# A change to a kernel

A Trainium2 kernel in Tile for eight cores. Each change is traced through the code before it is run; then its result is given, and at the end why.

## The inputs

From the reference program:

~~~python
D_MODEL = 1024
BATCH = 1
SEQ = 512
DEPTH = 2
CHUNK = 64
N_META = 16
BLOCK_Q = 128
N_PAD = BLOCK_Q - N_META
N_MIXERS = 2
D_FF = 2816
RMS_EPS = 1e-6
NEG_INF = -1e30
DA_HEADS = 8
DA_HEAD_DIM = D_MODEL // DA_HEADS // 2
DA_V_DIM = 2 * DA_HEAD_DIM
DA_QK_WIDTH = DA_HEADS * 2 * DA_HEAD_DIM
DA_IN_WIDTH = 2 * DA_QK_WIDTH + DA_HEADS * DA_V_DIM
GLA_HEADS = 4
GLA_KEY_WIDTH = D_MODEL // 2
GLA_VAL_WIDTH = D_MODEL
GLA_DK = GLA_KEY_WIDTH // GLA_HEADS
GLA_DV = GLA_VAL_WIDTH // GLA_HEADS
GLA_GATE_RANK = 16
GLA_GATE_NORM = 16.0
GLA_IN_WIDTH = 2 * GLA_KEY_WIDTH + 2 * GLA_VAL_WIDTH + GLA_GATE_RANK
N_A = (DEPTH + 1) // 2
N_B = DEPTH // 2
kernel_name = "hybrid_diffattn_gla_macaron"
_drawn_inputs = setup_float32
def setup_float32(seed: int = 0) -> dict:
    key = jax.random.key(0)
    ks = jax.random.split(key, 24)
    nrm = lambda k, shape, fan_in: jax.random.normal(k, shape, jnp.float32) * fan_in ** -0.5
    gain = lambda k, shape: 1.0 + 0.02 * jax.random.normal(k, shape, jnp.float32)
    return {
        "x": jax.random.normal(ks[0], (BATCH, SEQ, D_MODEL), jnp.float32),
        "meta": jax.random.normal(ks[1], (N_META, D_MODEL), jnp.float32),
        "ffn1_norm": gain(ks[2], (DEPTH, D_MODEL)),
        "ffn1_w_in": nrm(ks[3], (DEPTH, D_MODEL, 2 * D_FF), D_MODEL),
        "ffn1_w_out": nrm(ks[4], (DEPTH, D_FF, D_MODEL), D_FF),
        "mix_norm": gain(ks[5], (DEPTH, D_MODEL)),
        "ffn2_norm": gain(ks[6], (DEPTH, D_MODEL)),
        "ffn2_w_in": nrm(ks[7], (DEPTH, D_MODEL, 2 * D_FF), D_MODEL),
        "ffn2_w_out": nrm(ks[8], (DEPTH, D_FF, D_MODEL), D_FF),
        "da_w_in": nrm(ks[9], (N_A, D_MODEL, DA_IN_WIDTH), D_MODEL),
        "da_lambda": 0.1 * jax.random.normal(ks[10], (N_A, 4, DA_HEAD_DIM), jnp.float32),
        "da_subln": gain(ks[11], (N_A, DA_V_DIM)),
        "da_w_out": nrm(ks[12], (N_A, DA_HEADS * DA_V_DIM, D_MODEL), DA_HEADS * DA_V_DIM),
        "gla_w_in": nrm(ks[13], (N_B, D_MODEL, GLA_IN_WIDTH), D_MODEL),
        "gla_w_gate2": nrm(ks[14], (N_B, GLA_GATE_RANK, GLA_KEY_WIDTH), GLA_GATE_RANK),
        "gla_b_gate2": 0.1 * jax.random.normal(ks[15], (N_B, GLA_KEY_WIDTH), jnp.float32),
        "gla_norm": gain(ks[16], (N_B, GLA_DV)),
        "gla_w_out": nrm(ks[17], (N_B, GLA_VAL_WIDTH, D_MODEL), GLA_VAL_WIDTH),
        "final_norm": gain(ks[18], (D_MODEL,)),
    }
def setup_float32(seed=0):
    import zlib
    import numpy as np
    out = dict(_drawn_inputs(seed))
    spreads = {}
    factors = {'ffn1_norm': 3.421,
     'ffn2_norm': 5.683,
     'da_subln': 3.152,
     'gla_b_gate2': 2.676,
     'gla_norm': 6.579,
     'final_norm': 2.907}
    for name, (base, spread) in spreads.items():
        noise = np.random.default_rng([zlib.crc32(name.encode()), seed]).standard_normal(out[name].shape)
        drawn = base * np.exp(spread * noise) if base else spread * noise
        out[name] = __import__('jax').numpy.asarray(drawn.astype(out[name].dtype))
    for name, factor in factors.items():
        out[name] = (out[name] * factor).astype(out[name].dtype)
    return out
def setup_inputs():
    return {k: jnp.asarray(v).astype(jnp.bfloat16) for k, v in setup_float32(0).items()}
~~~

## The kernel

This version passes the check below. Parts that the changes do not touch are left out, as marked.

~~~python
from concourse import mybir
import concourse.bass as bass
from concourse.masks import make_identity
BF = mybir.dt.bfloat16
F32 = mybir.dt.float32
ACT = mybir.ActivationFunctionType
ALU = mybir.AluOpType
AX = mybir.AxisListType
ENG = mybir.EngineType
GROUPS = [list(range(8))]
CORES = ("core_a", "core_b", "hbm")
EPS = 1e-6
D, NT, FF, HC = 1024, 8, 2816, 352
PIECES = [(0, 128, 2), (128, 128, 0), (256, 128, 0), (384, 128, 0)]
LAM_INIT = 0.2
def input_shard_spec():
    return {
        "ffn1_w_out": (None, CORES, None),
        "ffn2_w_out": (None, CORES, None),
        "da_w_out": (None, CORES, None),
        "gla_w_out": (None, CORES, None),
        "gla_w_gate2": (None, None, ("core_a", "core_b")),
        "gla_b_gate2": (None, ("core_a", "core_b")),
    }
class Kernel:
    def __init__(self, tc, ins, outs):
        self.tc, self.nc, self.ins, self.out = tc, tc.nc, ins, outs[0]
    def bank(self, cols=512, dt=F32):
        return self.ps.tile([128, cols], dt, name="bk", tag="bk")
    def constants_first(self):
        nc, c = self.nc, self.cp
        self.ident = c.tile([128, 128], BF, name="ident")
        make_identity(nc, self.ident[:])
        self.mhalf = c.tile([128, 1], F32, name="mhalf")
        nc.vector.memset(self.mhalf[:], -0.5)
        self.ones = c.tile([128, 128], BF, name="ones")
        nc.vector.memset(self.ones[:], 1.0)
    def constants(self):
        nc, c = self.nc, self.cp
        self.suf = c.tile([128, 128], BF, name="suf")
# ... lines 41 to 46 left out
        for nm, v in (("epsD", D * EPS), ("epsA", 128 * EPS), ("epsG", 256 * EPS)):
            t = c.tile([128, 1], F32, name=nm)
            nc.gpsimd.memset(t[:], v)
            setattr(self, nm, t)
        self.ind = c.tile([128, 2], BF, name="ind")
# ... lines 52 to 54 left out
        self.mq = c.tile([128, 128], BF, name="mq")
        nc.gpsimd.memset(self.mq[:], 0.0)
        self.mk = c.tile([128, 64], BF, name="mk")
# ... lines 58 to 61 left out
    def gains_first(self):
        nc, c = self.nc, self.cp
        self.grow1 = c.tile([16, 128], BF, name="grow1")
        nc.scalar.dma_start(out=self.grow1[:], in_=self.ins["ffn1_norm"].rearrange("l (k p) -> (l k) p", p=128))
        self.g = c.tile([128, 64], F32, name="gains")
        self.gi = {}
        for i, nm in enumerate(("ffn1_norm", "mix_norm", "ffn2_norm")):
            for l in range(2):
                self.gi[nm, l] = 16 * i + 8 * l
        self.gi["final", 0] = 48
    def gains_first_apply(self):
        nc = self.nc
        gp = self.bank(128, BF)
        nc.tensor.transpose(gp[:, 0:16], self.grow1[:], self.ident[0:16, 0:16])
        nc.vector.tensor_scalar(out=self.g[:, 0:16], in0=gp[:, 0:16], scalar1=32.0, scalar2=None, op0=ALU.mult)
    def gains(self):
        nc, c, ins = self.nc, self.cp, self.ins
        pid = self.pid
        self.grow2 = rows = c.tile([48, 128], BF, name="grow2")
        nc.vector.memset(rows[:], 0.0)
        view = lambda a: a.rearrange("l (k p) -> (l k) p", p=128)
        nc.sync.dma_start(out=rows[0:16, :], in_=view(ins["mix_norm"]))
        nc.sync.dma_start(out=rows[16:32, :], in_=view(ins["ffn2_norm"]))
        nc.sync.dma_start(out=rows[32:40, :], in_=ins["final_norm"].rearrange("(k p) -> k p", p=128))
        nc.sync.dma_start(out=rows[40:41, :], in_=ins["da_subln"][0:1, :])
        gview = ins["gla_norm"][0:1, :]
        nc.sync.dma_start(out=rows[41:42, :], in_=gview[:, bass.ds((pid % 2) * 128, 128)])
        self.lp = c.tile([128, 4, 64], BF, name="lp")
        nc.sync.dma_start(out=self.lp[:], in_=ins["da_lambda"][0].partition_broadcast(128))
    def gains_apply(self):
        nc = self.nc
        gp = self.bank(128, BF)
        nc.tensor.transpose(gp[:, 0:48], self.grow2[:], self.ident[0:48, 0:48])
        for dst, a, b, v in (
            (16, 0, 40, 32.0),
            (56, 40, 41, (1.0 - LAM_INIT) * 128.0**0.5),
            (57, 41, 42, 16.0),
        ):
            nc.vector.tensor_scalar(out=self.g[:, dst : dst + b - a], in0=gp[:, a:b], scalar1=v, scalar2=None, op0=ALU.mult)
        self.g_sub, self.g_gla = self.g[:, 56:57], self.g[:, 57:58]
    def lam(self):
        nc, c, lp = self.nc, self.cp, self.lp
        pr = c.tile([128, 2, 64], F32, name="lpr")
        nc.vector.tensor_tensor(out=pr[:], in0=lp[:, 0::2, :], in1=lp[:, 1::2, :], op=ALU.mult)
        s = c.tile([128, 2], F32, name="lsum")
        nc.vector.tensor_reduce(out=s[:], in_=pr[:], axis=AX.X, op=ALU.add)
        e = c.tile([128, 2], F32, name="lexp")
        nc.scalar.activation(e[:], s[:], ACT.Exp)
        self.lamt = c.tile([128, 1], F32, name="lamt")
        nc.vector.tensor_tensor(out=self.lamt[:], in0=e[:, 0:1], in1=e[:, 1:2], op=ALU.subtract)
        nc.vector.tensor_scalar(out=self.lamt[:], in0=self.lamt[:], scalar1=LAM_INIT, scalar2=None, op0=ALU.add)
        self.lamc = c.tile([32, 1], F32, name="lamc")
        nc.vector.tensor_scalar(out=self.lamc[:], in0=self.lamt[0:32, :], scalar1=-1.0, scalar2=None, op0=ALU.mult)
        nc.vector.memset(self.lamc[0:16, :], 1.0)
    def weights(self):
        w, ins, pid = self.wp, self.ins, self.pid
        self.wi, self.wo, self.loads = {}, {}, []
        add = lambda dst, src: self.loads.append((dst, src))
        def ffn(nm, l):
            wi = w.tile([128, 8, 2, HC], BF, name=f"{nm}wi{l}")
            src = ins[nm + "_w_in"][l].rearrange("(k p) (t h) -> p k t h", p=128, t=2)
            for t in range(2):
                for kk in (0, 4):
                    add(wi[:, kk : kk + 4, t, :], src[:, kk : kk + 4, t, bass.ds(pid * HC, HC)])
            wo = w.tile([128, 3, D], BF, name=f"{nm}wo{l}")
            so = ins[nm + "_w_out"][l]
            add(wo[:, 0:2, :], so[0:256, :].rearrange("(k p) d -> p k d", p=128))
            add(wo[0:96, 2, :], so[256:352, :])
            self.wi[nm, l], self.wo[nm, l] = wi, wo
        ffn("ffn1", 0)
        self.daw = w.tile([128, 8, 3, 128], BF, name="daw")
        src = ins["da_w_in"][0].rearrange("(k p) (t h) -> p k t h", p=128, t=3)
        for t in range(3):
            add(self.daw[:, :, t, :], src[:, :, t, bass.ds(pid * 128, 128)])
        self.dawo = w.tile([128, D], BF, name="dawo")
# ... lines 137 to 139 left out
        self.gw = gw = w.tile([128, 8, 640 + 16], BF, name="glaw")
        src = ins["gla_w_in"][0].rearrange("(k p) h -> p k h", p=128)
        head, own, oth = pid // 2, pid, pid + 1 - (pid % 2) * 2
        for at, n, frm in (
            (0, 128, 2048 + own * 128),
            (128, 128, head * 128),
            (256, 128, 512 + head * 128),
            (384, 128, 1024 + own * 128),
            (512, 128, 1024 + oth * 128),
# ... lines 149 to 151 left out
        self.gwo = w.tile([128, D], BF, name="glawo")
        add(self.gwo[:], ins["gla_w_out"][0])
        self.wg = w.tile([17, 128], BF, name="wg2")
        add(self.wg[0:16, :], ins["gla_w_gate2"][0])
        add(self.wg[16:17, :], ins["gla_b_gate2"][0:1, :])
        ffn("ffn2", 1)
    def load(self, n, gate=True):
        nc = self.nc
        for dst, src in self.loads[:n]:
            if gate and dst.shape[0] > 1:
                at = dst
                while len(at.shape) > 2:
                    at = at[:, 0]
                nc.vector.memset(at[:, 0:1], 0.0)
            nc.sync.dma_start(out=dst, in_=src)
        del self.loads[:n]
    def load_x(self, p, eng):
        x0, nx, m = PIECES[p]
        t = self.io.tile([128, D], BF, name=f"xt{p}", tag=f"xt{p}", offset=2048 * p)
        eng.dma_start(out=t[:], in_=self.ins["x"][0, x0 : x0 + nx, :])
        self.xt.append(t)
        if p == 0:
            self.xm = self.io.tile([16, D], BF, name="xm", tag="xm", offset=8192)
            eng.dma_start(out=self.xm[:], in_=self.ins["meta"][:, :])
    def load_own(self):
        nc = self.nc
        self.xin = []
        for i, (x0, nx, m) in enumerate(PIECES):
            w = nx // 8
            t = self.io.tile([m + w, D], BF, name=f"xin{i}", tag=f"xin{i}", offset=10240 + 2048 * i)
            if m:
                nc.sync.dma_start(out=t[0:m, :], in_=self.ins["meta"][bass.ds(self.pid * m, m), :])
            nc.sync.dma_start(out=t[m : m + w, :], in_=self.ins["x"][0, bass.ds(self.pid * w + x0, w), :])
            self.xin.append(t)
    def start(self, p):
        nc = self.nc
        x0, nx, m = PIECES[p]
        n = self.w[p]
        gi = self.gi["ffn1_norm", 0]
        hn = self.hp.tile([128, 8, 8, n], BF, name="hn", tag=f"hn{p}")
        parts = [(self.xt[p], 128, m, 16)] + ([(self.xm, 16, 0, m)] if m else [])
        todo = []
        for i, (xt, rows, at, cnt) in enumerate(parts):
            xs = self.io.tile([128, D], BF, name="xs", tag=f"xs{i}{p % 2}", offset=18432 + 2048 * (2 if i else p % 2))
            v = self.sp.tile([128, 2], F32, name="xv", tag=f"xv{i}")
            nc.scalar.activation(xs[0:rows, :], xt[0:rows, :], ACT.Square, accum_out=v[0:rows, 0:1])
            nc.vector.tensor_scalar(out=v[0:rows, 0:1], in0=v[0:rows, 0:1], scalar1=D * EPS, scalar2=None, op0=ALU.add)
            nc.gpsimd.tensor_tensor(out=v[0:rows, 1:2], in0=v[0:rows, 0:1], in1=self.mhalf[0:rows, 0:1], op=ALU.pow)
            nc.vector.tensor_scalar(out=xs[0:rows, :], in0=xt[0:rows, :], scalar1=v[0:rows, 1:2], scalar2=None, op0=ALU.mult)
            todo.append((xs, rows, at, cnt))
        yield
        for xs, rows, at, cnt in todo:
            pt = self.bank(1024, BF)
            for k in range(8):
                nc.tensor.transpose(pt[:, k * rows : (k + 1) * rows], xs[0:rows, k * 128 : (k + 1) * 128], self.ident[0:rows, 0:rows])
            ptv = pt[:, 0 : 8 * rows].rearrange("p (k r f) -> p r k f", k=8, r=8)
            gb = self.g[:, gi : gi + 4].unsqueeze(1).unsqueeze(3).broadcast_to([128, 8, 4, cnt])
            nc.vector.tensor_tensor(out=hn[:, :, 0:4, at : at + cnt], in0=ptv[:, :, 0:4, :], in1=gb, op=ALU.mult)
            for k in range(4, 8):
                nc.scalar.activation(hn[:, :, k, at : at + cnt], ptv[:, :, k, :], ACT.Copy, scale=self.g[:, gi + k : gi + k + 1])
        self.hn[p] = hn
    def own(self, p):
        nc = self.nc
        n = self.w[p]
        pt = self.bank(8 * n, BF)
        for k in range(8):
            nc.tensor.transpose(pt[:, k * n : (k + 1) * n], self.xin[p][:, k * 128 : (k + 1) * 128], self.ident[0:n, 0:n])
        nc.vector.tensor_copy(self.h[p][:], pt[:, 0 : 8 * n].rearrange("p (k n) -> p k n", k=8))
    def rsqrt(self, x, out, t, eps_tile, eps):
# ... lines 221 to 226 left out
        v = self.sp.tile([128, t.shape[-1]], F32, name="nv", tag="nv")
        u = self.sp.tile([128, t.shape[-1]], F32, name="nu", tag="nu")
# ... lines 229 to 232 left out
        for i in range(2):
            nc.vector.scalar_tensor_tensor(out=u[:], in0=t, scalar=-0.5, in1=t, op0=ALU.mult, op1=ALU.mult)
            nc.vector.tensor_tensor(out=u[:], in0=u[:], in1=v[:], op=ALU.mult)
            nc.vector.scalar_tensor_tensor(out=out if i else t, in0=u[:], scalar=1.5, in1=t, op0=ALU.add, op1=ALU.mult)
    def gather(self, p, hs):
        tc, n = self.tc, self.w[p]
        every = self.hp.tile([128, 8, 8, n], BF, name="hn", tag=f"hn{p}")
        with tc.collective(replica_groups=GROUPS, shared_outs=[every[:]], sems=1, stream="ag") as cc:
            (s,) = cc.sems
            inc = cc.remote_dma_broadcast_einops(every[:], hs[:], remote_sem=s, repeat="R p k f -> S p R k f")
            cc.wait_inc(s, inc, acquire=[every[:]])
        self.hn[p] = every
    def reduce(self, p, y):
        tc, n = self.tc, self.w[p]
        d = self.hp.tile([128, 8, n], BF, name="d", tag=f"d{p}")
        with tc.collective(replica_groups=GROUPS, shared_outs=[d[:]], shared_ins=[y[:]], sems=1, stream="rs") as cc:
            (s,) = cc.sems
            inc = cc.remote_dma_broadcast_einops(d[:], y[:], remote_sem=s, reduce="R p S k f -> S p k f", op=ALU.add)
            cc.wait_inc(s, inc, acquire=[d[:]], acquire_for_writing=[y[:]])
        return d
    def post(self, p, y, coef, gi, last):
        nc, n = self.nc, self.w[p]
        d = self.reduce(p, y)
        yield 4.3
        h = self.h[p]
        nc.vector.scalar_tensor_tensor(out=h[:], in0=d[:], scalar=coef, in1=h[:], op0=ALU.mult, op1=ALU.add)
        sq = self.sp.tile([128, 8, n], BF, name="sq", tag="sq")
        nc.scalar.activation(sq[:], h[:], ACT.Square)
        hg = self.sp.tile([128, 8, n], F32, name="hg", tag="hg")
        g = self.g[:, gi : gi + 8].unsqueeze(2).broadcast_to([128, 8, n])
        nc.vector.tensor_tensor(out=hg[:], in0=h[:], in1=g, op=ALU.mult)
        yield 0.9
        pm = self.pn.tile([128, 512], F32, name="nm", tag="nm")
        for k in range(8):
            nc.tensor.matmul(pm[:, 0:n], lhsT=self.ones[:], rhs=sq[:, k, :], start=k == 0, stop=k == 7)
        rs = self.sp.tile([128, n], F32, name="rs", tag="rs")
        t = self.sp.tile([128, n], F32, name="rt", tag="rt")
        self.rsqrt(pm[:, 0:n], rs[:], t[:], self.epsD[:], D * EPS)
        hs = self.sp.tile([128, 8, n], BF, name="hs", tag=f"hs{p}")
        nc.vector.tensor_tensor(out=hs[:], in0=hg[:], in1=rs[:].unsqueeze(1).broadcast_to([128, 8, n]), op=ALU.mult)
        if last:
            yield 2.2
            self.emit_out(p, hs)
        else:
            self.gather(p, hs)
    def emit_out(self, p, hs):
        nc, tc = self.nc, self.tc
        x0, nx, m = PIECES[p]
        w = nx // 8
        pt = self.bank(1024, BF)
        for k in range(8):
            nc.tensor.transpose(pt[0:w, k * 128 : (k + 1) * 128], hs[:, k, m : m + w], self.ident[:])
        o = self.sp.tile([w, D], BF, name="o", tag="o")
        nc.vector.tensor_copy(o[:, 0:512], pt[0:w, 0:512])
        nc.scalar.copy(o[:, 512:1024], pt[0:w, 512:1024])
        every = self.io.tile([w, 8, D], BF, name="oe", tag=f"oe{p % 2}", offset=16384 * (p % 2))
        with tc.collective(replica_groups=GROUPS, shared_outs=[every[:]], sems=1, stream="ag") as cc:
            (s,) = cc.sems
            inc = cc.remote_dma_broadcast_einops(every[:], o[:], remote_sem=s, repeat="R p f -> S p R f")
            cc.wait_inc(s, inc, acquire=[every[:]])
        nc.sync.dma_start(out=self.out[0, x0 : x0 + nx, :].rearrange("(r p) d -> p r d", r=8), in_=every[:])
    def tick(self, us):
        self.now += us
        while self.queue and self.queue[0][0] <= self.now:
            self.step(self.queue.pop(0))
    def step(self, item):
        due, seq, p, g = item
        d = next(g, None)
        if d is not None:
            self.queue.append((max(due, self.now) + d, seq, p, g))
            self.queue.sort(key=lambda i: i[:2])
    def drain(self, p=None):
        while any(p is None or i[2] == p for i in self.queue):
            item = self.queue.pop(0)
            self.now = max(self.now, item[0])
            self.step(item)
    def push(self, p, g):
        self.seq += 1
        self.step((self.now, self.seq, p, g))
    def proj(self, p, w, M=128, bank=None, at=0):
        nc, N = self.nc, 8 * self.w[p]
        b = self.bank() if bank is None else bank
        for k in range(8):
            nc.tensor.matmul(b[0:M, at : at + N], lhsT=w(k), rhs=self.hn[p][:, :, k, :], start=k == 0, stop=k == 7, skip_group_check=True)
        return b
    def out_proj(self, p, y, parts):
        nc, N, n = self.nc, 8 * self.w[p], self.w[p]
        per = 512 // N
        groups = [list(range(m, min(m + per, 8))) for m in range(0, 8, per)]
        banks = [self.bank() for _ in groups]
        for ms, b in zip(groups, banks):
            for j, m in enumerate(ms):
                for i, (w, r) in enumerate(parts[:-1]):
                    nc.tensor.matmul(b[:, j * N : j * N + N], lhsT=w(m), rhs=r, start=i == 0 and j == 0, stop=False, skip_group_check=True)
        for q, (ms, b) in enumerate(zip(groups, banks)):
            for j, m in enumerate(ms):
                w, r = parts[-1]
                nc.tensor.matmul(
                    b[:, j * N : j * N + N], lhsT=w(m), rhs=r, start=len(parts) == 1 and j == 0, stop=True, skip_group_check=True
                )
            src = b[:, 0 : len(ms) * N].rearrange("p (j s f) -> p s j f", j=len(ms), s=8)
            dst = y[:, :, ms[0] : ms[0] + len(ms), :]
            if q % 2:
                nc.scalar.copy(dst, src)
            else:
                nc.vector.tensor_copy(dst, src)
    def ffn(self, nm, l, p, y):
        nc, N = self.nc, 8 * self.w[p]
        wi, wo = self.wi[nm, l], self.wo[nm, l]
        acts = []
        for i, M in enumerate((128, 128, 96)):
            b = self.proj(p, lambda k: wi[:, k, 0, i * 128 : i * 128 + M], M)
            self.proj(p, lambda k: wi[:, k, 1, i * 128 : i * 128 + M], M, b, N)
            sg = self.sp.tile([128, N], BF, name="sg", tag="sg")
            nc.scalar.activation(sg[0:M, :], b[0:M, 0:N], ACT.Silu)
            a = self.sp.tile([128, N], BF, name="a", tag=f"act{i}")
            nc.vector.tensor_tensor(out=a[0:M, :], in0=sg[0:M, :], in1=b[0:M, N : 2 * N], op=ALU.mult)
            acts.append(a)
            self.tick(N * 16 * 0.515e-3)
        parts = [
            ((lambda m, i=i, M=M: wo[0:M, i, m * 128 : (m + 1) * 128]), acts[i][0:M, :])
            for i, M in enumerate((128, 128, 96))
        ]
        self.out_proj(p, y, parts)
        self.now += N * 24 * 0.515e-3
    def split(self, p, b, xdst, mdst, scale=None):
        nc = self.nc
        x0, nx, m = PIECES[p]
        n = self.w[p]
        P = xdst.shape[0]
        src = b[0:P, :].rearrange("p (r f) -> p r f", r=8)
        s = 1.0 if scale is None else scale
        nc.scalar.activation(xdst.rearrange("p (r f) -> p r f", r=8), src[:, :, m:n], ACT.Copy, scale=s)
        if m:
            nc.vector.tensor_scalar(
                out=mdst.rearrange("p (r f) -> p r f", r=8), in0=src[:, :, 0:m], scalar1=s, scalar2=None, op0=ALU.mult
            )
    def tokens(self, p):
        x0, nx, m = PIECES[p]
        res = [(0, 16)] if m else []
        return res + [(1 + x0 // 128 + j, 128) for j in range(nx // 128)]
    def da_setup(self):
        nc, c = self.nc, self.cp
        self.qx = c.tile([128, 512], BF, name="qx")
        self.kx = c.tile([128, 512], BF, name="kx")
        self.qm = c.tile([128, 32], BF, name="qm")
        nc.gpsimd.memset(self.qm[:], 0.0)
        self.km = c.tile([128, 16], BF, name="km")
        self.v = c.tile([128, 5, 128], BF, name="vv")
        self.vx = c.tile([128, 512], BF, name="vx")
        self.vm = c.tile([128, 128], BF, name="vm")
        nc.gpsimd.memset(self.vm[:], 0.0)
        self.pm = c.tile([32, 128], BF, name="pmeta")
        nc.gpsimd.memset(self.pm[:], 0.0)
        self.ab = []
        for b in range(1, 5):
            t = c.tile([128, b * 128 + 128], BF, name=f"ab{b}")
            nc.gpsimd.memset(t[:, b * 128 :], 0.0)
            self.ab.append(t)
    def da(self, p, y):
        nc = self.nc
        x0, nx, m = PIECES[p]
        N, n = 8 * self.w[p], self.w[p]
        W = self.daw
        xs = slice(x0, x0 + nx)
        b = p + 1
        nk = 128 * b
        tot = nk + 16
        qk = self.proj(p, lambda k: W[:, k, 0, :])
        self.proj(p, lambda k: W[:, k, 1, :], bank=qk, at=N)
        vp = self.proj(p, lambda k: W[:, k, 2, :])
        if m:
            qv = qk[:, 0:N].rearrange("p (r f) -> p r f", r=8)
            nc.scalar.activation(self.qx[:, xs].rearrange("p (r f) -> p r f", r=8), qv[:, :, m:n], ACT.Copy, scale=0.125)
            for mp in range(2):
                h = slice(64 * mp, 64 * mp + 64)
                nc.vector.tensor_scalar(
                    out=self.qm[h, 16 * mp : 16 * mp + 16].rearrange("p (r f) -> p r f", r=8), in0=qv[h, :, 0:m], scalar1=0.125, scalar2=None, op0=ALU.mult
                )
        else:
            nc.scalar.activation(self.qx[:, xs], qk[:, 0:N], ACT.Copy, scale=0.125)
        self.split(p, qk[:, N : 2 * N], self.kx[:, xs], self.km[:])
        self.split(p, vp[:, 0:N], self.vx[:, xs], self.vm[:, 0:16])
        yield 1.8
        segs = [(0, tot)] if tot <= 512 else [(0, 512), (512, 16)]
        nseg = len(segs)
        banks = [[self.bank() for _ in segs] for _ in range(2)]
        nm = self.sp.tile([128, 2, 2], F32, name="nmx", tag="nmx")
        ls = self.sp.tile([128, 2, 2], F32, name="ls", tag="ls")
        for mp in range(2):
# ... lines 423 to 431 left out
        for mp in range(2):
# ... lines 433 to 436 left out
        pts = [self.sp.tile([128, 528], BF, name="pt", tag=f"pt{mp}") for mp in range(2)]
        for mp in range(2):
# ... lines 439 to 442 left out
        if m:
            mb = self.bank()
            nc.tensor.matmul(mb[0:32, 0:16], lhsT=self.qm[:], rhs=self.km[:], start=True, stop=True, skip_group_check=True)
            mx = self.sp.tile([32, 4], F32, name="mmx", tag="mmx")
# ... lines 447 to 450 left out
        lr = self.sp.tile([128, 2], F32, name="lrs", tag="lrs")
# ... lines 452 to 479 left out
        aT = self.sp.tile([128, 640], BF, name="aT", tag="aT")
# ... lines 481 to 498 left out
        sq = self.sp.tile([128, N], BF, name="osq", tag="osq0")
        nc.scalar.activation(sq[:], o[:, 0:N], ACT.Square)
        yield 0.4
        on = self.headnorm(p, [sq[:]], o, self.g_sub, self.epsA[:])
# ... lines 503 to 505 left out
    def headnorm(self, p, sqs, o, gain, eps_tile):
        nc = self.nc
        x0, nx, m = PIECES[p]
        N, n = 8 * self.w[p], self.w[p]
# ... lines 510 to 512 left out
        t = self.sp.tile([128, N], F32, name="ort", tag="ort")
        rs = self.sp.tile([128, N], F32, name="ors", tag="ors")
        self.rsqrt(sm[:, 0:N], rs[:], t[:], eps_tile, None)
        on = self.sp.tile([128, N], BF, name="on", tag="on")
# ... lines 517 to 523 left out
    def gla_setup(self):
        nc, c = self.nc, self.cp
        self.glr = c.tile([17, 528], BF, name="glr")
        nc.gpsimd.memset(self.glr[:], 1.0)
        self.gq = c.tile([128, 528], BF, name="gq")
        self.kvx = c.tile([128, 3, 512], BF, name="kvx")
        self.kvm = c.tile([128, 3, 128], BF, name="kvm")
        nc.gpsimd.memset(self.kvm[:], 0.0)
    def gla(self, p, y):
        nc = self.nc
        x0, nx, m = PIECES[p]
        N, n = 8 * self.w[p], self.w[p]
        W = self.gw
        xs = slice(16 + x0, 16 + x0 + nx)
# ... lines 538 to 541 left out
        kb_ = self.proj(p, lambda k: W[:, k, 256:384])
        def keep(b, i, at):
            v = b[:, at : at + N].rearrange("p (r f) -> p r f", r=8)
            nc.vector.tensor_copy(self.kvx[:, i, x0 : x0 + nx].rearrange("p (r f) -> p r f", r=8), v[:, :, m:n])
            if m:
                nc.vector.tensor_copy(self.kvm[:, i, 0:16].rearrange("p (r f) -> p r f", r=8), v[:, :, 0:m])
# ... lines 548 to 559 left out
        ls = self.sp.tile([128, 2, 128], BF, name="lsg", tag="lsg")
        az = self.sp.tile([128, 2, 128], F32, name="az", tag="az")
# ... lines 562 to 576 left out
        og = self.sp.tile([128, N], F32, name="og", tag="og")
# ... lines 578 to 580 left out
        for i, (t, rows) in enumerate(toks):
# ... lines 582 to 585 left out
            vv = self.sp.tile([128, 256], BF, name="gv", tag="gv")
# ... lines 587 to 593 left out
            eg = self.sp.tile([128, 128], F32, name="eg", tag="eg")
            nc.scalar.activation(eg[0:rows, :], gs[0:rows, 0:128], ACT.Exp)
            dc = self.sp.tile([128, 2], F32, name="dc", tag="dc")
            nc.scalar.activation(dc[:, 0 : len(chunks)], gs[:, 128 : 128 + len(chunks)], ACT.Exp)
            kd = self.sp.tile([128, 128], BF, name="kd", tag="kd")
# ... lines 599 to 602 left out
        sl = self.sp.tile([128, N], F32, name="sl", tag="sl")
# ... lines 604 to 607 left out
        todo = []
        for i, (t, rows) in enumerate(toks):
# ... lines 610 to 616 left out
            for ci, (r0, rn) in enumerate(chunks):
                src = kvps[ci][:, 0:256]
                S = self.sp.tile([128, 256], F32, name="S", tag=f"S{len(todo) % 2}")
# ... lines 620 to 626 left out
                Sb = self.sp.tile([128, 256], BF, name="Sb", tag=f"Sb{len(todo)}")
                nc.scalar.copy(Sb[:], S[:])
                todo.append((Sb, 16 + (t - 1) * 128 + r0, r0, rn) if t else (Sb, 0, nx, rn))
        sil = self.sp.tile([128, N], F32, name="sil", tag="sil")
# ... lines 631 to 639 left out
        sq = self.sp.tile([128, 2 * N], BF, name="osq", tag="osq")
        nc.scalar.activation(sq[:], oo[:, 0 : 2 * N], ACT.Square)
        yield 0.3
        on = self.headnorm(p, [sq[:, 0:N], sq[:, N : 2 * N]], oo, self.g_gla, self.epsG[:])
# ... lines 644 to 647 left out
    def run(self):
        tc, nc = self.tc, self.nc
        self.w = [m + nx // 8 for _, nx, m in PIECES]
        np_ = len(PIECES)
        self.now, self.seq, self.queue, self.lnexp = 0.0, 0, [], False
        with (
            tc.sbuf_pool(name="const", bufs=1) as self.cp,
            tc.sbuf_pool(name="weights", bufs=1) as self.wp,
            tc.sbuf_pool(name="io", bufs=1) as self.io,
            tc.sbuf_pool(name="work", bufs=2) as self.sp,
            tc.sbuf_pool(name="xch", bufs=1) as self.hp,
            tc.psum_pool(name="ps", bufs=7) as self.ps,
            tc.psum_pool(name="pn", bufs=1) as self.pn,
        ):
            with tc.manual_schedule(engines={ENG.PE, ENG.Activation, ENG.DVE, ENG.Pool, ENG.SP}):
                self.xt = []
                self.load_x(0, nc.scalar)
                self.pid = nc.sync.partition_id()
                self.gains_first()
                self.weights()
                self.load(4, False)
                nc.scalar.preload_act_table(ACT.Silu)
                self.load_x(1, nc.sync)
                self.load(2, False)
                self.load_x(2, nc.sync)
                self.load_x(3, nc.sync)
                self.load_own()
                self.constants_first()
                self.h = [self.cp.tile([128, 8, n], F32, name=f"h{i}") for i, n in enumerate(self.w)]
                self.hn = [None] * np_
                self.gains()
                starts = [self.start(p) for p in range(np_)]
                next(starts[0])
                self.gains_first_apply()
                next(starts[0], None)
                self.constants()
                next(starts[1])
                self.da_setup()
                self.gla_setup()
                stages = [
                    (("ffn1", 0), 0.5, self.gi["mix_norm", 0]),
                    ("da", 1.0, self.gi["ffn2_norm", 0]),
                    (("ffn2", 0), 0.5, self.gi["ffn1_norm", 1]),
                    (("ffn1", 1), 0.5, self.gi["mix_norm", 1]),
                    ("gla", 1.0, self.gi["ffn2_norm", 1]),
                    (("ffn2", 1), 0.5, self.gi["final", 0]),
                ]
                for si, (fn, coef, gi) in enumerate(stages):
                    last = si == len(stages) - 1
                    if isinstance(fn, tuple):
                        self.lnexp = False
                        for p in range(np_):
                            self.drain(p)
                            y = self.hp.tile([128, 8, 8, self.w[p]], BF, name="y", tag=f"y{p}")
                            self.ffn(fn[0], fn[1], p, y)
                            if si == 0:
                                if p + 1 < np_:
                                    next(starts[p + 1], None)
                                if p + 2 < np_:
                                    next(starts[p + 2])
                                self.own(p)
                                if p == 0:
                                    self.gains_apply()
                            self.push(p, self.post(p, y, coef, gi, last))
                            self.load(2)
                            self.tick(0)
                    else:
                        self.lnexp = True
                        nc.scalar.preload_act_table_set("natural_log_exp_and_others")
                        if fn == "da":
                            self.lam()
                        ys = [self.hp.tile([128, 8, 8, self.w[p]], BF, name="y", tag=f"y{p}") for p in range(np_)]
                        gens = [getattr(self, fn)(p, ys[p]) for p in range(np_)]
                        order = {
                            "da": "00 01 10 02 11 03 20 04 12 21 13 05 30 14 22 15 31 23 24 32 25 33 34 35",
                            "gla": "00 01 02 03 10 04 11 05 12 06 13 07 20 14 21 15 22 16 23 17 30 24 31 25 32 26 33 27 34 35 36 37",
                        }[fn]
                        lastph = 5 if fn == "da" else 7
                        for o in order.split():
                            p, ph = int(o[0]), int(o[1])
                            if ph == 0:
                                self.drain(p)
                            us = next(gens[p])
                            if ph == lastph:
                                self.push(p, self.post(p, ys[p], coef, gi, last))
                                self.load(2)
                            self.tick(us)
                self.drain()
def kernel(tc, ins, outs):
    Kernel(tc, ins, outs).run()
~~~

## The check

Each version is built for the chip and then run in the instruction-level simulator with its race detector on. The run must end, and the outputs must be finite and agree with the reference within bounds. A version can fail by a data race, a semaphore race, a deadlock, NaN or inf, wrong values, a read of memory that it has not written, or a refusal by the build. The simulator fills memory that was never written with NaN and refuses most reads of bytes that still belong to an earlier tile. Tile gives a tile its slot at its first write; tiles of one tag take their slots in the order in which the code first writes them, while other ready work may be reordered; a deadlock over slots is found when the kernel is built.

## Change 1, to the kernel above

~~~diff
--- before.py
+++ after.py
@@ -99,14 +99,16 @@
         ):
             nc.vector.tensor_scalar(out=self.g[:, dst : dst + b - a], in0=gp[:, a:b], scalar1=v, scalar2=None, op0=ALU.mult)
         self.g_sub, self.g_gla = self.g[:, 56:57], self.g[:, 57:58]
-    def lam(self):
+    def lam_sums(self):
         nc, c, lp = self.nc, self.cp, self.lp
         pr = c.tile([128, 2, 64], F32, name="lpr")
         nc.vector.tensor_tensor(out=pr[:], in0=lp[:, 0::2, :], in1=lp[:, 1::2, :], op=ALU.mult)
-        s = c.tile([128, 2], F32, name="lsum")
-        nc.vector.tensor_reduce(out=s[:], in_=pr[:], axis=AX.X, op=ALU.add)
+        self.lsum = c.tile([128, 2], F32, name="lsum")
+        nc.vector.tensor_reduce(out=self.lsum[:], in_=pr[:], axis=AX.X, op=ALU.add)
+    def lam(self):
+        nc, c = self.nc, self.cp
         e = c.tile([128, 2], F32, name="lexp")
-        nc.scalar.activation(e[:], s[:], ACT.Exp)
+        nc.scalar.activation(e[:], self.lsum[:], ACT.Exp)
         self.lamt = c.tile([128, 1], F32, name="lamt")
         nc.vector.tensor_tensor(out=self.lamt[:], in0=e[:, 0:1], in1=e[:, 1:2], op=ALU.subtract)
         nc.vector.tensor_scalar(out=self.lamt[:], in0=self.lamt[:], scalar1=LAM_INIT, scalar2=None, op0=ALU.add)
@@ -120,12 +122,14 @@
         def ffn(nm, l):
             wi = w.tile([128, 8, 2, HC], BF, name=f"{nm}wi{l}")
             src = ins[nm + "_w_in"][l].rearrange("(k p) (t h) -> p k t h", p=128, t=2)
+            n = 4 if nm == "ffn1" and l == 0 else 2
             for t in range(2):
-                for kk in (0, 4):
-                    add(wi[:, kk : kk + 4, t, :], src[:, kk : kk + 4, t, bass.ds(pid * HC, HC)])
+                for kk in range(0, 8, n):
+                    add(wi[:, kk : kk + n, t, :], src[:, kk : kk + n, t, bass.ds(pid * HC, HC)])
             wo = w.tile([128, 3, D], BF, name=f"{nm}wo{l}")
             so = ins[nm + "_w_out"][l]
-            add(wo[:, 0:2, :], so[0:256, :].rearrange("(k p) d -> p k d", p=128))
+            add(wo[:, 0, :], so[0:128, :])
+            add(wo[:, 1, :], so[128:256, :])
             add(wo[0:96, 2, :], so[256:352, :])
             self.wi[nm, l], self.wo[nm, l] = wi, wo
         ffn("ffn1", 0)
@@ -173,16 +177,15 @@
         if p == 0:
             self.xm = self.io.tile([16, D], BF, name="xm", tag="xm", offset=8192)
             eng.dma_start(out=self.xm[:], in_=self.ins["meta"][:, :])
-    def load_own(self):
-        nc = self.nc
-        self.xin = []
-        for i, (x0, nx, m) in enumerate(PIECES):
-            w = nx // 8
-            t = self.io.tile([m + w, D], BF, name=f"xin{i}", tag=f"xin{i}", offset=10240 + 2048 * i)
-            if m:
-                nc.sync.dma_start(out=t[0:m, :], in_=self.ins["meta"][bass.ds(self.pid * m, m), :])
-            nc.sync.dma_start(out=t[m : m + w, :], in_=self.ins["x"][0, bass.ds(self.pid * w + x0, w), :])
-            self.xin.append(t)
+    def load_own(self, i):
+        nc = self.nc
+        x0, nx, m = PIECES[i]
+        w = nx // 8
+        t = self.io.tile([m + w, D], BF, name=f"xin{i}", tag=f"xin{i}", offset=10240 + 2048 * i)
+        if m:
+            nc.sync.dma_start(out=t[0:m, :], in_=self.ins["meta"][bass.ds(self.pid * m, m), :])
+        nc.sync.dma_start(out=t[m : m + w, :], in_=self.ins["x"][0, bass.ds(self.pid * w + x0, w), :])
+        self.xin.append(t)
     def start(self, p):
         nc = self.nc
         x0, nx, m = PIECES[p]
@@ -200,15 +203,19 @@
             nc.vector.tensor_scalar(out=xs[0:rows, :], in0=xt[0:rows, :], scalar1=v[0:rows, 1:2], scalar2=None, op0=ALU.mult)
             todo.append((xs, rows, at, cnt))
         yield
-        for xs, rows, at, cnt in todo:
-            pt = self.bank(1024, BF)
-            for k in range(8):
-                nc.tensor.transpose(pt[:, k * rows : (k + 1) * rows], xs[0:rows, k * 128 : (k + 1) * 128], self.ident[0:rows, 0:rows])
-            ptv = pt[:, 0 : 8 * rows].rearrange("p (k r f) -> p r k f", k=8, r=8)
-            gb = self.g[:, gi : gi + 4].unsqueeze(1).unsqueeze(3).broadcast_to([128, 8, 4, cnt])
-            nc.vector.tensor_tensor(out=hn[:, :, 0:4, at : at + cnt], in0=ptv[:, :, 0:4, :], in1=gb, op=ALU.mult)
-            for k in range(4, 8):
-                nc.scalar.activation(hn[:, :, k, at : at + cnt], ptv[:, :, k, :], ACT.Copy, scale=self.g[:, gi + k : gi + k + 1])
+        for i, (xs, rows, at, cnt) in enumerate(todo):
+            for k0 in (0, 4) if i == 0 else (0,):
+                nk = 4 if i == 0 else 8
+                pt = self.bank(1024, BF)
+                for k in range(nk):
+                    nc.tensor.transpose(pt[:, k * rows : (k + 1) * rows], xs[0:rows, (k0 + k) * 128 : (k0 + k + 1) * 128], self.ident[0:rows, 0:rows])
+                ptv = pt[:, 0 : nk * rows].rearrange("p (k r f) -> p r k f", k=nk, r=8)
+                if k0 == 0:
+                    gb = self.g[:, gi : gi + nk].unsqueeze(1).unsqueeze(3).broadcast_to([128, 8, nk, cnt])
+                    nc.vector.tensor_tensor(out=hn[:, :, 0:nk, at : at + cnt], in0=ptv, in1=gb, op=ALU.mult)
+                else:
+                    for k in range(nk):
+                        nc.scalar.activation(hn[:, :, k0 + k, at : at + cnt], ptv[:, :, k, :], ACT.Copy, scale=self.g[:, gi + k0 + k : gi + k0 + k + 1])
         self.hn[p] = hn
     def own(self, p):
         nc = self.nc
@@ -237,7 +244,7 @@
     def gather(self, p, hs):
         tc, n = self.tc, self.w[p]
         every = self.hp.tile([128, 8, 8, n], BF, name="hn", tag=f"hn{p}")
-        with tc.collective(replica_groups=GROUPS, shared_outs=[every[:]], sems=1, stream="ag") as cc:
+        with tc.collective(replica_groups=GROUPS, shared_outs=[every[:]], sems=1, stream=f"ag{p % 2}") as cc:
             (s,) = cc.sems
             inc = cc.remote_dma_broadcast_einops(every[:], hs[:], remote_sem=s, repeat="R p k f -> S p R k f")
             cc.wait_inc(s, inc, acquire=[every[:]])
@@ -245,7 +252,7 @@
     def reduce(self, p, y):
         tc, n = self.tc, self.w[p]
         d = self.hp.tile([128, 8, n], BF, name="d", tag=f"d{p}")
-        with tc.collective(replica_groups=GROUPS, shared_outs=[d[:]], shared_ins=[y[:]], sems=1, stream="rs") as cc:
+        with tc.collective(replica_groups=GROUPS, shared_outs=[d[:]], shared_ins=[y[:]], sems=1, stream=f"rs{p % 2}") as cc:
             (s,) = cc.sems
             inc = cc.remote_dma_broadcast_einops(d[:], y[:], remote_sem=s, reduce="R p S k f -> S p k f", op=ALU.add)
             cc.wait_inc(s, inc, acquire=[d[:]], acquire_for_writing=[y[:]])
@@ -253,7 +260,7 @@
     def post(self, p, y, coef, gi, last):
         nc, n = self.nc, self.w[p]
         d = self.reduce(p, y)
-        yield 4.3
+        yield "B"
         h = self.h[p]
         nc.vector.scalar_tensor_tensor(out=h[:], in0=d[:], scalar=coef, in1=h[:], op0=ALU.mult, op1=ALU.add)
         sq = self.sp.tile([128, 8, n], BF, name="sq", tag="sq")
@@ -261,7 +268,7 @@
         hg = self.sp.tile([128, 8, n], F32, name="hg", tag="hg")
         g = self.g[:, gi : gi + 8].unsqueeze(2).broadcast_to([128, 8, n])
         nc.vector.tensor_tensor(out=hg[:], in0=h[:], in1=g, op=ALU.mult)
-        yield 0.9
+        yield "C"
         pm = self.pn.tile([128, 512], F32, name="nm", tag="nm")
         for k in range(8):
             nc.tensor.matmul(pm[:, 0:n], lhsT=self.ones[:], rhs=sq[:, k, :], start=k == 0, stop=k == 7)
@@ -271,7 +278,7 @@
         hs = self.sp.tile([128, 8, n], BF, name="hs", tag=f"hs{p}")
         nc.vector.tensor_tensor(out=hs[:], in0=hg[:], in1=rs[:].unsqueeze(1).broadcast_to([128, 8, n]), op=ALU.mult)
         if last:
-            yield 2.2
+            yield "O"
             self.emit_out(p, hs)
         else:
             self.gather(p, hs)
@@ -286,29 +293,22 @@
         nc.vector.tensor_copy(o[:, 0:512], pt[0:w, 0:512])
         nc.scalar.copy(o[:, 512:1024], pt[0:w, 512:1024])
         every = self.io.tile([w, 8, D], BF, name="oe", tag=f"oe{p % 2}", offset=16384 * (p % 2))
-        with tc.collective(replica_groups=GROUPS, shared_outs=[every[:]], sems=1, stream="ag") as cc:
+        with tc.collective(replica_groups=GROUPS, shared_outs=[every[:]], sems=1, stream=f"ag{p % 2}") as cc:
             (s,) = cc.sems
             inc = cc.remote_dma_broadcast_einops(every[:], o[:], remote_sem=s, repeat="R p f -> S p R f")
             cc.wait_inc(s, inc, acquire=[every[:]])
         nc.sync.dma_start(out=self.out[0, x0 : x0 + nx, :].rearrange("(r p) d -> p r d", r=8), in_=every[:])
-    def tick(self, us):
-        self.now += us
-        while self.queue and self.queue[0][0] <= self.now:
-            self.step(self.queue.pop(0))
-    def step(self, item):
-        due, seq, p, g = item
-        d = next(g, None)
-        if d is not None:
-            self.queue.append((max(due, self.now) + d, seq, p, g))
-            self.queue.sort(key=lambda i: i[:2])
+    def push(self, p, g):
+        self.queue.append([p, g, next(g)])
+    def adv(self, phase=None):
+        if self.queue and phase in (None, self.queue[0][2]):
+            item = self.queue[0]
+            item[2] = next(item[1], None)
+            if item[2] is None:
+                self.queue.pop(0)
     def drain(self, p=None):
-        while any(p is None or i[2] == p for i in self.queue):
-            item = self.queue.pop(0)
-            self.now = max(self.now, item[0])
-            self.step(item)
-    def push(self, p, g):
-        self.seq += 1
-        self.step((self.now, self.seq, p, g))
+        while any(p is None or i[0] == p for i in self.queue):
+            self.adv()
     def proj(self, p, w, M=128, bank=None, at=0):
         nc, N = self.nc, 8 * self.w[p]
         b = self.bank() if bank is None else bank
@@ -336,7 +336,7 @@
                 nc.scalar.copy(dst, src)
             else:
                 nc.vector.tensor_copy(dst, src)
-    def ffn(self, nm, l, p, y):
+    def ffn(self, nm, l, p, y, hook):
         nc, N = self.nc, 8 * self.w[p]
         wi, wo = self.wi[nm, l], self.wo[nm, l]
         acts = []
@@ -348,13 +348,12 @@
             a = self.sp.tile([128, N], BF, name="a", tag=f"act{i}")
             nc.vector.tensor_tensor(out=a[0:M, :], in0=sg[0:M, :], in1=b[0:M, N : 2 * N], op=ALU.mult)
             acts.append(a)
-            self.tick(N * 16 * 0.515e-3)
+            hook(i)
         parts = [
             ((lambda m, i=i, M=M: wo[0:M, i, m * 128 : (m + 1) * 128]), acts[i][0:M, :])
             for i, M in enumerate((128, 128, 96))
         ]
         self.out_proj(p, y, parts)
-        self.now += N * 24 * 0.515e-3
     def split(self, p, b, xdst, mdst, scale=None):
         nc = self.nc
         x0, nx, m = PIECES[p]
@@ -398,21 +397,23 @@
         b = p + 1
         nk = 128 * b
         tot = nk + 16
-        qk = self.proj(p, lambda k: W[:, k, 0, :])
-        self.proj(p, lambda k: W[:, k, 1, :], bank=qk, at=N)
+        q = self.proj(p, lambda k: W[:, k, 0, :])
+        kk = self.proj(p, lambda k: W[:, k, 1, :])
         vp = self.proj(p, lambda k: W[:, k, 2, :])
+        slots = lambda t, lo, hi: t.rearrange("p (r f) -> p r f", r=8)[:, :, lo:hi]
+        natural = lambda t: t.rearrange("p (r f) -> p r f", r=8)
+        qv = q[:, 0:N]
+        nc.vector.tensor_scalar(out=natural(self.qx[:, xs]), in0=slots(qv, m, n), scalar1=0.125, scalar2=None, op0=ALU.mult)
         if m:
-            qv = qk[:, 0:N].rearrange("p (r f) -> p r f", r=8)
-            nc.scalar.activation(self.qx[:, xs].rearrange("p (r f) -> p r f", r=8), qv[:, :, m:n], ACT.Copy, scale=0.125)
             for mp in range(2):
                 h = slice(64 * mp, 64 * mp + 64)
                 nc.vector.tensor_scalar(
-                    out=self.qm[h, 16 * mp : 16 * mp + 16].rearrange("p (r f) -> p r f", r=8), in0=qv[h, :, 0:m], scalar1=0.125, scalar2=None, op0=ALU.mult
+                    out=natural(self.qm[h, 16 * mp : 16 * mp + 16]), in0=slots(qv[h, :], 0, m), scalar1=0.125, scalar2=None, op0=ALU.mult
                 )
-        else:
-            nc.scalar.activation(self.qx[:, xs], qk[:, 0:N], ACT.Copy, scale=0.125)
-        self.split(p, qk[:, N : 2 * N], self.kx[:, xs], self.km[:])
-        self.split(p, vp[:, 0:N], self.vx[:, xs], self.vm[:, 0:16])
+        for src, x_, m_ in ((kk, self.kx, self.km[:]), (vp, self.vx, self.vm[:, 0:16])):
+            nc.scalar.copy(natural(x_[:, xs]), slots(src[:, 0:N], m, n))
+            if m:
+                nc.scalar.copy(natural(m_), slots(src[:, 0:N], 0, m))
         yield 1.8
         segs = [(0, tot)] if tot <= 512 else [(0, 512), (512, 16)]
         nseg = len(segs)
@@ -649,7 +650,7 @@
         tc, nc = self.tc, self.nc
         self.w = [m + nx // 8 for _, nx, m in PIECES]
         np_ = len(PIECES)
-        self.now, self.seq, self.queue, self.lnexp = 0.0, 0, [], False
+        self.queue, self.lnexp = [], False
         with (
             tc.sbuf_pool(name="const", bufs=1) as self.cp,
             tc.sbuf_pool(name="weights", bufs=1) as self.wp,
@@ -660,7 +661,7 @@
             tc.psum_pool(name="pn", bufs=1) as self.pn,
         ):
             with tc.manual_schedule(engines={ENG.PE, ENG.Activation, ENG.DVE, ENG.Pool, ENG.SP}):
-                self.xt = []
+                self.xt, self.xin = [], []
                 self.load_x(0, nc.scalar)
                 self.pid = nc.sync.partition_id()
                 self.gains_first()
@@ -668,14 +669,17 @@
                 self.load(4, False)
                 nc.scalar.preload_act_table(ACT.Silu)
                 self.load_x(1, nc.sync)
-                self.load(2, False)
+                self.load(3, False)
+                self.load_own(0)
                 self.load_x(2, nc.sync)
-                self.load_x(3, nc.sync)
-                self.load_own()
                 self.constants_first()
                 self.h = [self.cp.tile([128, 8, n], F32, name=f"h{i}") for i, n in enumerate(self.w)]
                 self.hn = [None] * np_
                 self.gains()
+                self.load_x(3, nc.sync)
+                for p in range(1, np_):
+                    self.load_own(p)
+                self.load(4, False)
                 starts = [self.start(p) for p in range(np_)]
                 next(starts[0])
                 self.gains_first_apply()
@@ -692,46 +696,68 @@
                     ("gla", 1.0, self.gi["ffn2_norm", 1]),
                     (("ffn2", 1), 0.5, self.gi["final", 0]),
                 ]
+                orders = {
+                    "da": "00 C 01 10 02 B 03 04 C 11 05 12 20 13 14 21 15 B 22 30 C 23 24 31 25 B 32 C 33 34 35",
+                    "gla": "00 C 01 02 03 B 10 04 11 05 C 06 12 07 13 20 14 21 15 16 22 17 B 23 C 30 24 31 25 26 32 27 B 33 C 34 35 36 37",
+                }
                 for si, (fn, coef, gi) in enumerate(stages):
                     last = si == len(stages) - 1
+                    ys = [self.hp.tile([128, 8, 8, self.w[p]], BF, name="y", tag=f"y{p}") for p in range(np_)]
+                    post = lambda p: self.push(p, self.post(p, ys[p], coef, gi, last))
                     if isinstance(fn, tuple):
                         self.lnexp = False
+                        mixer_next = not last and not isinstance(stages[si + 1][0], tuple)
+                        after_mixer = si > 0 and not isinstance(stages[si - 1][0], tuple)
                         for p in range(np_):
                             self.drain(p)
-                            y = self.hp.tile([128, 8, 8, self.w[p]], BF, name="y", tag=f"y{p}")
-                            self.ffn(fn[0], fn[1], p, y)
-                            if si == 0:
-                                if p + 1 < np_:
+                            def hook(i):
+                                if si == 0 and i == 0 and p > 0:
+                                    self.own(p - 1)
+                                if si == 0 and i == 1 and p + 1 < np_:
                                     next(starts[p + 1], None)
-                                if p + 2 < np_:
-                                    next(starts[p + 2])
+                                if si == 0 and i == 2 and p == 0:
+                                    self.gains_apply()
+                                if si == 0 and i == 2 and p == 1:
+                                    self.lam_sums()
+                                if after_mixer and p < 2:
+                                    if i < 2:
+                                        self.adv("BC"[i])
+                                elif i == 0:
+                                    self.adv("C")
+                                elif i == 2:
+                                    self.adv("O")
+                                if si or p:
+                                    self.load(1)
+                                if i == 2 and mixer_next and p == np_ - 1:
+                                    nc.scalar.preload_act_table_set("natural_log_exp_and_others")
+                            self.ffn(fn[0], fn[1], p, ys[p], hook)
+                            if si == 0 and p + 2 < np_:
+                                next(starts[p + 2])
+                            if si == 0 and p == np_ - 1:
                                 self.own(p)
-                                if p == 0:
-                                    self.gains_apply()
-                            self.push(p, self.post(p, y, coef, gi, last))
-                            self.load(2)
-                            self.tick(0)
+                            post(p)
+                            if not (after_mixer and p == 0):
+                                self.adv("B")
                     else:
                         self.lnexp = True
-                        nc.scalar.preload_act_table_set("natural_log_exp_and_others")
-                        if fn == "da":
-                            self.lam()
-                        ys = [self.hp.tile([128, 8, 8, self.w[p]], BF, name="y", tag=f"y{p}") for p in range(np_)]
                         gens = [getattr(self, fn)(p, ys[p]) for p in range(np_)]
-                        order = {
-                            "da": "00 01 10 02 11 03 20 04 12 21 13 05 30 14 22 15 31 23 24 32 25 33 34 35",
-                            "gla": "00 01 02 03 10 04 11 05 12 06 13 07 20 14 21 15 22 16 23 17 30 24 31 25 32 26 33 27 34 35 36 37",
-                        }[fn]
                         lastph = 5 if fn == "da" else 7
-                        for o in order.split():
+                        for o in orders[fn].split():
+                            if o in "BC":
+                                self.adv(o)
+                                continue
                             p, ph = int(o[0]), int(o[1])
                             if ph == 0:
                                 self.drain(p)
-                            us = next(gens[p])
+                            next(gens[p])
+                            if o == "00" and fn == "da":
+                                self.lam()
+                            if ph == lastph - 1 and p == np_ - 1:
+                                nc.scalar.preload_act_table(ACT.Silu)
                             if ph == lastph:
-                                self.push(p, self.post(p, ys[p], coef, gi, last))
-                                self.load(2)
-                            self.tick(us)
+                                post(p)
+                            if ph in (1, 3):
+                                self.load(1)
                 self.drain()
 def kernel(tc, ins, outs):
     Kernel(tc, ins, outs).run()
~~~

### Trace

1. Hunks in order.
 - `lam` is split: `lam_sums` writes `lpr` and `self.lsum`, and `lam` reads `self.lsum`.
 - `weights`: every `ffn` but the first splits `wi` into 8 loads. `wo` becomes 3 loads everywhere.
 - `load_own(i)` handles one piece and appends to `self.xin`.
 - `start`: the 128-row part uses two banks of four transposes, and the meta part uses one bank of eight.
 - `gather`, `reduce`, `emit_out`: streams become `ag{p % 2}` and `rs{p % 2}`.
 - `post` yields labels "B", "C", "O". The timed queue becomes a FIFO with `adv(phase)`.
 - `ffn` takes `hook`.
 - `da` phase 0 puts q, k and v in three banks.
 - `run`: load order, `ys` per stage, table preloads, `orders`, and the places of `own`, `start`, `gains_apply`, `lam_sums`, `load`.

2. `lam_sums`. Who writes `self.lp` before it is read? `gains()` issues that DMA before any stage, and `lam_sums` runs in stage 0 at p=1, i=2. `lam` runs after `next(gens[0])` for "00". The printed first phase of `da` (up to `yield 1.8`) reads neither `lamt` nor `lamc`, so the later call has no early reader there.

3. Load counts. The first `ffn` has 4 + 3 = 7 loads, and `load(4)` plus `load(3)` take exactly these. `load(4, False)` then takes the three `daw` parts and the next entry; lines 137 to 139 are left out, so that entry is not named here. Afterwards stage 0 calls `load(1)` 9 times (p=1..3, three hooks), da 8, stage 2 12, stage 3 12, gla 8: cumulative 9, 17, 29, 41, 49. If two ffn sets of 11 come next, the first needs 11 by stage 2 (17 available) and the second 22 by stage 3 (29 available). The gate column works for the new shapes: `[128,2,352]` reduces to `[128,352]`, and `wo[:, 0, :]` is already two-dimensional.

4. `start`. With rows=128, nk=4: `pt[:, 0:512]` splits as k=4, r=8, f=16, which matches cnt=16. With k0=0 the vector multiply fills hn 0:4, and with k0=4 the scalar copies fill 4..7 with gain `gi + 4 + k`. For meta, rows=16, nk=8: 128 columns, f=2, cnt=2, all eight k by the vector engine. Each bank holds 1024 bf16, 2 KiB, one PSUM bank. All of hn is written.

5. `da` phase 0. The scalar engine reads PSUM from `kk` and `vp`, the vector engine reads `q`, and both write SBUF. Views: `slots(qv, m, n)` gives `[128,8,16]` and `natural(self.qx[:, xs])` gives `[128,8,16]`. For `qv[h, :]` at p=0 the shape is `[64,8,2]`, matching 16 columns. Three banks instead of two: between 01 and 02 stand the two score banks, possibly `mb`, and 10's three, six of seven. The exact lifetimes sit in left-out lines and are not settled here.

6. Phase strings. In "da", p=0..3 each show phases 0 to 5 once, in order; "gla" shows 0 to 7 once per piece. Phase 06 now precedes 12, 16 precedes 22, 26 precedes 32, so earlier pieces finish sooner. The preloads only move table loads: Silu in the passing version is reached after a mixer stage without an explicit preload.

7. Streams. Each collective still has one semaphore, its own `wait_inc`, and buffers tagged per piece. How the builder orders two streams against each other is not printed, and the Trainium skill does not say.

8. Queue. `push` does `self.queue.append([p, g, next(g)])`: `next(g)` runs `reduce` and stops at "B". `adv("B")` runs the head only if its label is "B". Could a piece's gather be missed before its `hn` is used? `drain(p)` precedes each ffn and each phase 0, and empties the head until p is gone. Middle trip, stage 2: the queue enters as [2:B, 3:B]; p=0 hooks run B and C for 2; `post(0)` leaves [3:B, 0:B]; p=1 hooks finish 3; `post(1)` and `adv("B")` leave [0:C, 1:B]. Both gathers precede ffn of pieces 2 and 3. Only one post is ever between B and C, so tags `sq` and `hg` with two slots suffice. Last stage: p=2 does C at i=0 and O at i=2 for piece 0, p=3 the same for piece 1, and the final `drain` ends the rest.

9. `own`. Does `self.h[p]` hold the residual before the B part of `post` reads it? The old loop called `self.own(p)` before `self.push(p, ...)`. The new one calls it in two places: in `hook`, `if si == 0 and i == 0 and p > 0: self.own(p - 1)`, and after the ffn, `if si == 0 and p == np_ - 1: self.own(p)`.

 First trip, si=0, p=0. Hooks 0, 1, 2 run: no `own`, since p is 0. `self.ffn` returns; `next(starts[2])` runs; p is not 3, so no `own`. `post(0)` pushes [0, g, "B"]. Next comes `if not (after_mixer and p == 0): self.adv("B")`. `after_mixer` is `si > 0 and ...`, False at si=0, so the condition is True. The head label is "B", so the generator resumes at `h = self.h[p]` and issues `scalar_tensor_tensor(out=h[:], in0=d[:], scalar=coef, in1=h[:], ...)`. Its `in1` is h0.

10. Has anything else written h0? `self.h` is only created with `self.cp.tile(...)`; the printed writers are `own` (`nc.vector.tensor_copy(self.h[p][:], ...)`) and this very instruction. Neither `constants` nor `da_setup`, both partly left out, has a printed use of `self.h`, and the passing version needs none since `own` precedes its post.

 `own(0)` comes in p=1, hook i=0, after the whole first projection of piece 1. Both writers are on the vector engine, under `manual_schedule` that names DVE, and a read traced before the write cannot depend on it. So the first h0 access is a read of unwritten SBUF, NaN-filled in the simulator.

11. Other pieces. At p=1, `own(0)` overwrites h0, losing the update, then `post(1)` and `adv("B")` read h1 before `own(1)` at p=2. The same holds for h2. Only p=3 has `own(3)` ahead of `post(3)`. If the read were tolerated, NaN would flow from `sq` and `hg` into hs and the gather at "C".

12. Weighing. The certain fault on every schedule is step 9: the B step of piece 0 in stage 0 reads h0 before `own(0)`. It comes at the first post, ahead of any question of how two streams are ordered. The expected first report is a read of memory never written; NaN, or a builder complaint about an unwritten tile, is the lesser alternative.

Verdict before the run: it reads memory that it has not written, or goes out of bounds (chance of passing: 3 in 100).

### Result

The version read memory that it had not written, or went out of bounds.

~~~text
concourse.bass_interp.WorkerFailure: Worker process crashed during simulation: 1 (exit code 1), 2 (exit code 1), 4 (exit code 1), 6 (exit code 1), 7 (exit code 1), 8 (exit code 1)
Worker 1 raised RuntimeError: Attempt to read data for sbuf tensor h0_163 (id: 29) accessed memory that's uninitialized
(The other workers' errors are in this exception's `raised`, and on stderr.)
~~~

## Trying a fix

Step 9 of the trace found this fault: `h0_163` is `self.h[0]`, which the stage 0 "B" part reads before `own(0)`; step 11 finds the same slip for pieces 1 and 2. A repair must write each `self.h[p]` before the generator of `post` can pass "B". Its own first hook does that and keeps the transposes inside `ffn`.

~~~diff
--- before.py
+++ after.py
@@ -712,6 +712,6 @@
                             self.drain(p)
                             def hook(i):
-                                if si == 0 and i == 0 and p > 0:
-                                    self.own(p - 1)
+                                if si == 0 and i == 0:
+                                    self.own(p)
                                 if si == 0 and i == 1 and p + 1 < np_:
                                     next(starts[p + 1], None)
@@ -734,6 +734,4 @@
                             if si == 0 and p + 2 < np_:
                                 next(starts[p + 2])
-                            if si == 0 and p == np_ - 1:
-                                self.own(p)
                             post(p)
                             if not (after_mixer and p == 0):
~~~

Each residual is now written once, in hook 0 of its own piece, before `post(p)` can reach "B"; `load_own` has issued all four sources before the stages. The extra bank in hook 0 is released by the copy that follows at once. What remains is what the first fault hid: the two streams per kind. They look likely to hold. Chance of passing: 80 in 100.

The patched version passed the check.

The run confirms that `own(p)` in the first hook of its own `ffn` closes the fault; on a chip the patched version was not run. It is a cure: it moves the write of each residual ahead of the update that reads it. It gives up the delayed place of `own`, inside the next piece's `ffn`, for pieces 0 to 2. Another place to mend is just before `post(p)`. The streams, banks and load order passed only together; no run tested them alone.

## Why change 1 failed

The deciding rule comes from the code: `own(p)` is the only printed writer of `self.h[p]` before the residual update, so it has to be traced before the generator of `post` can pass "B". In the first kernel `self.own(p)` stood before `self.push(...)`, which protected these lines. A chip would be harmed too (not run): for pieces 0 to 2 h would start from leftover bytes, and the late `own` would overwrite the update.

The trace in hindsight. The forecast of the trace was right. Step 9 decided it, by running the p=0 trip and reading the guard at si=0; step 10 looked for other printed writers of h0 and step 11 followed the later pieces. Two side remarks in the trace are false, and neither bears on the verdict. Step 7 says that the buffers of each collective are tagged per piece, but in `emit_out` the tile `every` has the tag `oe{p % 2}`, shared by two pieces, and `o` has one tag for all four. Step 10 calls `da_setup` partly left out, but it is printed whole; only `constants` has lines left out. Recounted: the `load(1)` calls 9, 17, 29, 41, 49 and the queue [0:C, 1:B] in stage 2 hold. Steps 3 and 5 rested partly on left-out lines and said so, and step 7 left the order between streams open. The failing run settled neither the loads of step 3 nor the order between streams. The patched version leaves streams, banks and loads as change 1 set them and passes the check, so together they hold there.

To carry over. When a timed queue becomes explicit advances and an initialising call moves into a later hook, run the first trip by hand: wherever a generator is advanced past a read of a buffer, the first write of that buffer must already have been traced.
